# Retention phase rescheduled: per-head software pipeline, moved value projections and branch loads, new buffer counts

A Trainium2 kernel in Tile, reviewed for correctness before it was run.

## The reference

~~~python
import jax, jax.numpy as jnp
from jax import lax
import numpy as np
D_MODEL = 2048
BATCH = 1
SEQ = 512
DEPTH = 1
RET_HEADS = 8
RET_QK_DIM = 128
RET_V_DIM = 128
RET_QK_WIDTH = RET_HEADS * RET_QK_DIM
RET_WIDTH = RET_HEADS * RET_V_DIM
CONV_WIDTH = D_MODEL // 2
CONV_GROUPS = 8
CONV_K = 3
CHUNK = 128
N_BRANCH = 2
ROPE_BASE = 10000.0
EPS = 1e-6
COL_SIZES = (RET_QK_WIDTH, RET_QK_WIDTH, RET_WIDTH, RET_WIDTH,
             CONV_WIDTH, CONV_WIDTH, CONV_WIDTH, CONV_WIDTH,
             N_BRANCH * D_MODEL)
COL_SPLITS = tuple(int(c) for c in np.cumsum(COL_SIZES)[:-1])
IN_COLS = int(sum(COL_SIZES))
BRANCH_WIDTH = RET_WIDTH
kernel_name = "hybrid_retention_shortconv_gated_block"
def rmsnorm(x, gain):
    xf = x.astype(jnp.float32)
    y = xf * lax.rsqrt(jnp.mean(xf * xf, axis=-1, keepdims=True) + EPS)
    return (y * gain.astype(jnp.float32)).astype(x.dtype)
def rotary(x):
    s, dh = x.shape[1], x.shape[-1]
    pos = jnp.arange(s, dtype=jnp.float32)
    inv_freq = ROPE_BASE ** (-jnp.arange(0, dh, 2, dtype=jnp.float32) / dh)
    ang = pos[:, None] * inv_freq[None, :]
    cos = jnp.cos(ang)[None, :, None, :]
    sin = jnp.sin(ang)[None, :, None, :]
    xf = x.astype(jnp.float32)
    x1, x2 = jnp.split(xf, 2, axis=-1)
    return jnp.concatenate([x1 * cos - x2 * sin, x2 * cos + x1 * sin], axis=-1)
def retention_dir(q, k, v, log_gamma, strict):
    b, h, s, dk = q.shape
    dv = v.shape[-1]
    n = s // CHUNK
    qc = q.reshape(b, h, n, CHUNK, dk)
    kc = k.reshape(b, h, n, CHUNK, dk)
    vc = v.reshape(b, h, n, CHUNK, dv)
    pos = jnp.arange(CHUNK, dtype=jnp.float32)
    diff = pos[:, None] - pos[None, :]
    mask = (diff > 0) if strict else (diff >= 0)
    lg = log_gamma[:, None, None]
    decay = jnp.where(mask[None], jnp.exp(jnp.where(mask, diff, 0.0)[None] * lg), 0.0)
    scores = jnp.einsum('bhncd,bhnld->bhncl', qc, kc) * decay[None, :, None]
    intra = jnp.einsum('bhncl,bhnle->bhnce', scores, vc)
    k_w = jnp.exp((CHUNK - pos)[None, :] * log_gamma[:, None])
    kv = jnp.einsum('bhncd,hc,bhnce->bhnde', kc, k_w, vc)
    chunk_decay = jnp.exp(CHUNK * log_gamma)[None, :, None, None]
    def step(state, kv_n):
        return chunk_decay * state + kv_n, state
    _, states = lax.scan(step, jnp.zeros((b, h, dk, dv), jnp.float32), jnp.moveaxis(kv, 2, 0))
    states = jnp.moveaxis(states, 0, 2)
    q_w = jnp.exp(pos[None, :] * log_gamma[:, None])
    cross = jnp.einsum('bhncd,hc,bhnde->bhnce', qc, q_w, states)
    return (intra + cross).reshape(b, h, s, dv)
def bidirectional_retention(q, k, v, logit_fwd, logit_bwd):
    lg_f = jax.nn.log_sigmoid(logit_fwd.astype(jnp.float32))
    lg_b = jax.nn.log_sigmoid(logit_bwd.astype(jnp.float32))
    fwd = retention_dir(q, k, v, lg_f, strict=False)
    flip = lambda t: jnp.flip(t, axis=2)
    bwd = flip(retention_dir(flip(q), flip(k), flip(v), lg_b, strict=True))
    return fwd + bwd
def short_conv_centred(u, w):
    rhs = w[:, None, :].astype(u.dtype)
    return lax.conv_general_dilated(
        u, rhs, window_strides=(1,), padding=[(CONV_K // 2, CONV_K // 2)],
        dimension_numbers=('NWC', 'WIO', 'NWC'), feature_group_count=u.shape[-1])
def setup_inputs(seed: int = 0) -> dict:
    key = jax.random.key(seed)
    ks = jax.random.split(key, 12)
    f32 = jnp.float32
    x = jax.random.normal(ks[0], (BATCH, SEQ, D_MODEL), f32)
    norm_gain = 1.0 + 0.02 * jax.random.normal(ks[1], (DEPTH, D_MODEL), f32)
    w_in = jax.random.normal(ks[2], (DEPTH, D_MODEL, IN_COLS), f32) * D_MODEL ** -0.5
    base_logit = jnp.log(2.0 ** (5.0 + jnp.arange(RET_HEADS, dtype=f32)) - 1.0)
    decay_logit_fwd = base_logit[None] + 0.1 * jax.random.normal(ks[3], (DEPTH, RET_HEADS), f32)
    decay_logit_bwd = base_logit[None] + 0.1 * jax.random.normal(ks[4], (DEPTH, RET_HEADS), f32)
    ret_gn_gain = 1.0 + 0.02 * jax.random.normal(ks[5], (DEPTH, RET_WIDTH), f32)
    conv_w = jax.random.normal(ks[6], (DEPTH, CONV_K, CONV_WIDTH), f32) * CONV_K ** -0.5
    w_branch = jax.random.normal(ks[7], (DEPTH, N_BRANCH, BRANCH_WIDTH, D_MODEL), f32) * BRANCH_WIDTH ** -0.5
    w_out = jax.random.normal(ks[8], (DEPTH, D_MODEL, D_MODEL), f32) * D_MODEL ** -0.5
    final_gain = 1.0 + 0.02 * jax.random.normal(ks[9], (D_MODEL,), f32)
    return {"x": x, "norm_gain": norm_gain, "w_in": w_in,
            "decay_logit_fwd": decay_logit_fwd, "decay_logit_bwd": decay_logit_bwd,
            "ret_gn_gain": ret_gn_gain, "conv_w": conv_w, "w_branch": w_branch,
            "w_out": w_out, "final_gain": final_gain}
def reference(x, norm_gain, w_in, decay_logit_fwd, decay_logit_bwd, ret_gn_gain,
              conv_w, w_branch, w_out, final_gain):
    b, s, _ = x.shape
    for layer in range(DEPTH):
        h = rmsnorm(x, norm_gain[layer])
        proj = jnp.einsum('bsd,df->bsf', h, w_in[layer])
        q, k, v, g_ret, c_b, c_c, c_x, g_conv, merge_logits = jnp.split(proj, COL_SPLITS, axis=-1)
        q = rotary(q.reshape(b, s, RET_HEADS, RET_QK_DIM))
        k = rotary(k.reshape(b, s, RET_HEADS, RET_QK_DIM)) * (RET_QK_DIM ** -0.5)
        v = v.reshape(b, s, RET_HEADS, RET_V_DIM).astype(jnp.float32)
        to_bhsd = lambda t: jnp.transpose(t, (0, 2, 1, 3))
        o = bidirectional_retention(to_bhsd(q), to_bhsd(k), to_bhsd(v),
                                    decay_logit_fwd[layer], decay_logit_bwd[layer])
        o = jnp.transpose(o, (0, 2, 1, 3))
        o = o * lax.rsqrt(jnp.mean(o * o, axis=-1, keepdims=True) + EPS)
        o = o.reshape(b, s, RET_WIDTH) * ret_gn_gain[layer].astype(jnp.float32)
        branch_ret = (o * jax.nn.silu(g_ret.astype(jnp.float32))).astype(x.dtype)
        conv = short_conv_centred(c_c * c_x, conv_w[layer])
        branch_conv = c_b * conv * jax.nn.silu(g_conv)
        branches = jnp.stack([branch_ret, branch_conv], axis=2)
        up = jnp.einsum('bsnf,nfd->bsnd', branches, w_branch[layer])
        gates = jax.nn.sigmoid(merge_logits.reshape(b, s, N_BRANCH, D_MODEL))
        merged = jnp.sum(gates * up, axis=2)
        out = jnp.einsum('bsd,de->bse', merged, w_out[layer])
        x = x + out.astype(x.dtype)
    return rmsnorm(x, final_gain)
_drawn_inputs = setup_inputs
def setup_inputs(seed=0):
    import zlib
    import numpy as np
    out = dict(_drawn_inputs(seed))
    spreads = {}
    factors = {'norm_gain': 3.16, 'ret_gn_gain': 8.0, 'final_gain': 2.784}
    for name, (base, spread) in spreads.items():
        noise = np.random.default_rng([zlib.crc32(name.encode()), seed]).standard_normal(out[name].shape)
        drawn = base * np.exp(spread * noise) if base else spread * noise
        out[name] = __import__('jax').numpy.asarray(drawn.astype(out[name].dtype))
    for name, factor in factors.items():
        out[name] = (out[name] * factor).astype(out[name].dtype)
    return out
~~~

## The kernel before

This version passed the check below.

Parts that the change does not touch are left out, as marked.

~~~python
from contextlib import ExitStack
import numpy as np
import concourse.bass as bass
import concourse.tile as tile
from concourse import mybir
from concourse.masks import make_identity
from concourse._compat import with_exitstack
F32 = mybir.dt.float32
F32R = mybir.dt.float32r
I32 = mybir.dt.int32
AF = mybir.ActivationFunctionType
ALU = mybir.AluOpType
PSUM = bass.MemoryType.PSUM
P = 128
S = 512
D = 2048
H = 8
KT = D // P
NT = S // P
BW = 1024
EPS = 1e-6
TW = S + (NT - 1) * P
OFF = (NT - 1) * P
# ... lines 24 to 39 left out
):
# ... lines 41 to 43 left out
    const = ctx.enter_context(tc.tile_pool(name="const", bufs=1))
    big = ctx.enter_context(tc.tile_pool(name="big", bufs=1))
    tpp = ctx.enter_context(tc.tile_pool(name="tp", bufs=3, reuse_waits="tile"))
    WF = 7 * 256
    dr = ctx.enter_context(tc.tile_pool(name="dr", bufs=1, space=bass.MemoryType.DRAM))
    psx = ExitStack()
    pools = {"ps": psx.enter_context(tc.tile_pool(name="psA", bufs=2, space=PSUM))}
    def acc_tile():
        return pools["ps"].tile([P, 2, S], F32, name="acc", tag="acc")
    def T():
        return tpp.tile([P, 2, S], F32, name="T", tag="T")
    warm = const.tile([P, 1], F32, name="warm")
    nc.gpsimd.memset(warm, 0.0)
    nc.scalar.activation(warm, warm, AF.Copy)
    NG, GG, CW = KT, BW // P, 3 * BW // P
    NROW = GG + CW
    colp = const.tile([P, NG + NROW], F32, name="colp")
    lg = const.tile([P, 2, H], F32, name="lg")
    XC = D // S
    ssx = const.tile([P, NT, XC], F32, name="ssx")
    gate_d = dr.tile([2, KT, P, S], F32, name="gate_d")
    ret_d = dr.tile([GG, P, S], F32, name="ret_d")
    conv_d = dr.tile([GG, P, S], F32, name="conv_d")
    m1_d = dr.tile([KT, P, S], F32, name="m1_d")
    k_d = dr.tile([H, P, S], F32, name="k_d")
    q_d = dr.tile([H, P, S], F32, name="q_d")
    g_d = dr.tile([H, P, S], F32, name="g_d")
    v_d = dr.tile([H // 2, P, NT * 2 * P], F32, name="v_d")
    a21_d = dr.tile([2, KT // 2, P, 256], F32R, name="a21_d")
    hx = ExitStack()
    rsx = ExitStack()
    rsp = rsx.enter_context(tc.tile_pool(name="rsp", bufs=1, side="right", reuse_waits="tile"))
    rsrow = rsp.tile([P, S], F32, name="rsrow")
    rot = rsp.tile([P, 2, S], F32, name="rot")
    pools["wp"] = hx.enter_context(tc.tile_pool(name="wp", bufs=3, side="right", reuse_waits="tile"))
    RS = -8192.0
# ... lines 80 to 95 left out
    def load(pc, lo=0, hi=None):
        a, b = pc["dims"]
        if lo == 0:
            if pc.get("x4"):
                pc["F"] = fin["lr"].tile([P, WF], F32, name="raw", tag="raw4")
            else:
                pc["F"] = pools["wp"].tile([P, pools.get("WF", WF)], F32, name="raw", tag="raw", bufs=3)
            pc["raw"] = pc["F"][:, : a * b].rearrange("p (a b) -> p a b", a=a)
        pin(nc.sync.dma_start(out=pc["raw"][:, lo:hi], in_=pc["src"][:, lo:hi]))
    def split(pc, lo=0, hi=None):
        a, b = pc["dims"]
        if lo == 0:
            fl = []
            for n, k in (("whi", 3), ("wlo", 2)):
                if pc.get("last", 8) < 8 - k:
                    fl.append(fin[n][pc["last"]])
                else:
                    fl.append(pools["wp"].tile([P, pools.get("WF", WF)], F32R, name=n, tag=n, bufs=k))
            if pc.get("forms"):
                sums(pc)
                pc["w"] = fl
                split_to(fl[0], fl[1], pc["F"])
                return
            pc["w"] = [f[:, : a * b].rearrange("p (a b) -> p a b", a=a) for f in fl]
        split_to(pc["w"][0][:, lo:hi], pc["w"][1][:, lo:hi], pc["raw"][:, lo:hi])
    def sums(pc):
        f = pc["F"]
        low = f[:, 0:512].rearrange("p (r c x) -> p r c x", r=2, c=2)
        b12 = f[:, 512:1024].rearrange("p (r c x) -> p r c x", r=2, c=2)[:, :, 1, :]
        s = f[:, 1024:].rearrange("p (f r x) -> p f r x", f=3, r=2)
        b21, b22 = low[:, :, 0, :], low[:, :, 1, :]
        diag = bass.AP(b22.tensor, b22.offset, [b22.ap[0], [256, 2], [384, 2], [1, P]])
        both21 = b21.unsqueeze(2).broadcast_to([P, 2, 2, P])
        nc.vector.tensor_tensor(s[:, 0:2].rearrange("p f r x -> p r f x"), diag, both21, op=ALU.add)
        nc.vector.tensor_tensor(b21, s[:, 1], b22, op=ALU.add)
        nc.vector.tensor_tensor(s[:, 2], b21, b12, op=ALU.add)
    def split_to(hi, lo, src):
        pin(nc.scalar.activation(hi, src, AF.Copy))
        pin(nc.vector.tensor_tensor(lo, src, hi.bitcast(F32), op=ALU.subtract))
    def mm3(acc, l, r, start, stop, **kw):
        (lh, ll), (rh, rl) = l, r
        pin(nc.tensor.matmul(acc, lh, rh, start=start, stop=False, **kw))
        pin(nc.tensor.matmul(acc, lh, rl, start=False, stop=False, **kw))
        pin(nc.tensor.matmul(acc, ll, rh, start=False, stop=stop, **kw))
    background = []
    later = []
    def split_upto(n):
        while state["split"] < min(n, state["limit"]):
            split(pieces[state["split"]])
            state["split"] += 1
    def run(upto):
        while state["used"] < upto:
            i = state["used"]
            while state["loaded"] < min(i + 4, state["limit"]):
                load(pieces[state["loaded"]])
                state["loaded"] += 1
            split_upto(i + (3 if i >= XC - 1 else 1))
            pieces[i]["use"](pieces[i])
            state["used"] += 1
            for x in later:
                x[0] -= 1
            while later and later[0][0] < 0:
                later.pop(0)[1]()
            if background:
                for f in background.pop(0):
                    f()
    win = w_in[0].rearrange("(k p) c -> p k c", p=P)
    def group(src, nk, rhs, post, mid=None, ahead=None):
        st = {}
        for q in range(nk // 4):
            def use(pc, q=q):
                if q == 0:
                    st["acc"] = acc_tile()
                    if ahead:
                        ahead()
                wh, wl = pc["w"]
                first = bool(mid) and q == 0
                for n in range(8):
                        j, k = (n % 2, n // 2) if first else (n // 4, n % 4)
                        kt = 4 * q + k
                        c = slice(j * P, (j + 1) * P)
                        for t, r in rhs(kt):
                            mm3(
                                st["acc"][:, j, t : t + r.shape[2]],
                                (wh[:, k, c], wl[:, k, c]),
# ... lines 181 to 184 left out
                            )
                        if n == 1 and mid:
                            mid(q)
                if q == nk // 4 - 1:
                    post(st["acc"])
            pieces.append({"dims": (4, 256), "src": src[:, 4 * q : 4 * q + 4, :], "use": use})
    def group_s(src, post):
        st = {}
# ... lines 193 to 197 left out
        for q in range(KT // 4):
            def use(pc, q=q):
                if q == 0:
                    tiles = [fin["p4"].tile([P, 2, S], F32, name="acc", tag="acc") for _ in range(2)]
                    st["acc"] = tiles if state["banks"] else tiles[::-1]
                    state["banks"] += 1
                for n, (bank, half, b, a) in enumerate(order):
                    acc = st["acc"][bank // 2][:, bank % 2, half * 256 : half * 256 + 256]
                    for r in range(2):
                        x = token_form(a, q + 4 * r)
                        mm3(
                            acc,
                            [weight_form(w, b, r) for w in pc["w"]],
                            (x[:, 0], x[:, 1]),
                            q == 0 and r == 0 and n in seen,
                            q == KT // 4 - 1 and r == 1,
                            skip_group_check=True,
                        )
                if q == KT // 4 - 1:
                    post(combine(*st["acc"]))
            rows = src.rearrange("p (i q) c -> p i q c", q=4)[:, :, q, :]
            pieces.append({"dims": (4, 256), "src": rows, "use": use, "forms": True})
    def weight_form(w, name, r):
        at = {"v": 0, "b22": 128, "b11": 512, "b12": 640}
        if name in at:
            o = 256 * r + at[name]
        else:
            o = 1024 + 256 * "zuw".index(name) + 128 * r
        return w[:, o : o + 128]
    def token_form(name, j):
        if name in ("a11", "a12", "a22"):
            return h_part(j + 8 * (name[2] == "1"), 256 * (name[1] == "2"))
        i = ("d6", "d4", "a1", "a7").index(name)
        return part["forms"][j % 4][:, :, j // 4, i, :]
    def combine(x, y):
        t = T()
        flat = t.rearrange("p j (i s) -> p (j i) s", i=2)
        halves = lambda v: v.rearrange("p (i s) -> p i s", i=2)
        o = state["banks"] % 2 * 2 * S
        s, d = [halves(fin["sd"][:, o + i * S : o + i * S + S]) for i in range(2)]
# ... lines 238 to 244 left out
        nc.vector.tensor_tensor(flat[:, 0:4:3, :], d, halves(y[:, 1, :]), op=ALU.add)
        return t
    def token_forms(j):
        f4 = T().rearrange("p k (i s) -> p (k i) s", i=2)
        add = lambda o, x: nc.vector.tensor_tensor(o, x[:, 0].bitcast(F32), x[:, 1].bitcast(F32), op=ALU.add)
        for n, (kt, t) in enumerate(((8 + j, 0), (8 + j, 256))):
            add(f4[:, n], h_part(kt, t))
# ... lines 252 to 258 left out
        split_to(fm[:, 0, j // 4], fm[:, 1, j // 4], g)
    def group_tok(src, post):
        st = {}
        for q in range(KT // 4):
            def use(pc, q=q):
                if q == 0:
# ... lines 265 to 267 left out
                for t in range(NT):
                    for k in range(4):
# ... lines 270 to 272 left out
                        mm3(
                            av[:, t, :],
                            (x[:, 0, c], x[:, 1, c]),
                            (wh[:, k, :], wl[:, k, :]),
                            kt == 0 and t % 2 == 0,
                            kt == KT - 1,
                            skip_group_check=True,
                        )
                if q == KT // 4 - 1:
                    post(st["acc"])
            pieces.append({"dims": (4, 256), "src": src[:, 4 * q : 4 * q + 4, :], "use": use})
    h1 = big.tile([P, 2, KT // 2, S], F32R, name="h1", tag="h1")
    h00 = big.tile([P, 2, KT // 2, 256], F32R, name="h00", tag="h00")
    hold = {}
    def h_part(kt, t):
        j = kt % 8
        if kt < 8:
            return h1[:, :, j, t : t + 256]
        return hold["h10"](j) if t else h00[:, :, j, :]
    def h_rows(kt):
        if kt < 8:
            return [(0, h1[:, :, kt, :])]
        return [(0, h_part(kt, 0)), (256, h_part(kt, 256))]
    part = {}
    rps = {}
    def tmp(n="tmp"):
        return rps["sb"].tile([P, S], F32, name=n, tag="tmp", bufs=5)
    xst = ExitStack()
    xp = xst.enter_context(tc.tile_pool(name="xp", bufs=2, side="right", reuse_waits="tile"))
    rows = xp.tile([NROW, P], F32, name="rows", bufs=1)
    grow = xp.tile([NG, P], F32, name="grow", bufs=1)
    nc.scalar.dma_start(out=grow, in_=norm_gain[0].rearrange("(a p) -> a p", p=P))
    lraw = xp.tile([P, 2, H], F32, name="lraw", bufs=1)
    ident = xp.tile([P, P], F32, name="ident", bufs=1)
    make_identity(nc, ident)
    onesf = xp.tile([P, P], F32, name="onesf", bufs=1)
    nc.gpsimd.memset(onesf, 1.0 / P)
    xb = [xp.tile([P, 2, NT, S], F32, name=f"xb{i}", tag="xb") for i in range(2)]
    xc = [xb[c // 2][:, c % 2] for c in range(XC)]
    def load_x(c, lo=0, hi=S):
        for t in range(NT):
            pin(nc.sync.dma_start(out=xc[c][:, t, lo:hi], in_=xs[t][:, c * S + lo : c * S + hi]))
    def split_k(k):
        if k % 2:
            split(pieces[0], k - 1, k + 1)
    def transpose_x(c, then=None):
        for k in range(NT):
            kt = c * NT + k
            pt = xps.tile([P, S], F32, name="xtp")
# ... lines 322 to 334 left out
    def square_x(c):
        for t in range(NT):
            junk = xp.tile([P, S], F32, name="junk", tag="junk")
# ... lines 338 to 343 left out
    def rms_x():
        a = const.tile([P, NT], F32, name="msx")
        nc.vector.tensor_reduce(a, ssx, axis=mybir.AxisListType.X, op=ALU.add)
        nc.vector.tensor_scalar(a, a, 1.0 / D, EPS, op0=ALU.mult, op1=ALU.add)
        rs = const.tile([P, NT], F32, name="rsx")
# ... lines 349 to 352 left out
        sp = xps.tile([P, S], F32, name="xtp")
# ... lines 354 to 359 left out
        for i in range(2):
            nc.vector.tensor_tensor(rot[:, i, :], rot[:, i, :], rsrow, op=ALU.mult)
        return rs
    def log_decays():
        l16 = lraw.rearrange("p a h -> p (a h)")
# ... lines 365 to 384 left out
    def both(row):
        return row.unsqueeze(1).broadcast_to([P, 2, S])
    def pair(d, i):
        return d[2 * i : 2 * i + 2].rearrange("d p s -> p d s")
    def rotary_post(d, i):
        def post(acc):
            if "rs" not in rps:
                rps["rs"] = rms_x()
            sw = T()
            r = T() if acc.tensor.name.startswith("acc") else acc
            nc.scalar.activation(sw[0:64], acc[64:128], AF.Copy)
            nc.scalar.activation(sw[64:128], acc[0:64], AF.Copy)
# ... lines 397 to 399 left out
            nc.gpsimd.dma_start(out=pair(d, i), in_=r)
        return post
    def v_post(i):
        def post(acc):
            v = T().rearrange("p a b -> p (a b)")
            av = acc.rearrange("p b (u c) -> p (b u) c", u=2)
            for t in range(NT):
                nc.scalar.activation(v[:, t * 256 : t * 256 + 256], av[:, t, :], AF.Copy, scale=rps["rs"][:, t : t + 1])
            nc.gpsimd.dma_start(out=v_d[i], in_=v)
        return post
    def g_post(i):
        def post(t):
# ... lines 412 to 414 left out
            for j in range(2):
                c = colp[:, NG + 2 * i + j : NG + 2 * i + j + 1]
                nc.vector.scalar_tensor_tensor(sg[:, j], t[:, j], c, sg[:, j], op0=ALU.mult, op1=ALU.mult)
            nc.gpsimd.dma_start(out=pair(g_d, i), in_=sg)
        return post
    SCALE = float(np.float32(P) ** np.float32(-0.5))
    def decay_table(h):
        tb = rps["sb"].tile([P, TW], F32, name="tb", bufs=1)
        dist = rps["dist"]
        nc.vector.tensor_scalar(tb, dist, lg[:, 1, h : h + 1], None, op0=ALU.mult)
        nc.vector.scalar_tensor_tensor(tb, dist, lg[:, 0, h : h + 1], tb, op0=ALU.mult, op1=ALU.min)
        nc.scalar.activation(tb, tb, AF.Exp)
        heads[h]["tb"] = tb
    def score(h, m):
        hd = heads[h]
        (qh, ql), (kh, kl) = hd["q"], hd["k"]
        sp = rps["p"].tile([P, S], F32, name="sp", tag="sp")
        c = slice(m * P, (m + 1) * P)
        mm3(sp, (kh[:, c], kl[:, c]), (qh, ql), True, True)
        s = tmp()
        o0 = OFF - m * P
        nc.vector.scalar_tensor_tensor(s, sp, SCALE, hd["tb"][:, o0 : o0 + S], op0=ALU.mult, op1=ALU.mult)
        sh = rps["sb"].tile([P, S], F32R, name="sh", bufs=3)
        sl = rps["sb"].tile([P, S], F32R, name="sl", bufs=3)
        split_to(sh, sl, s)
        hd["s", m] = (sh, sl)
    def outp(h, m):
        hd = heads[h]
        if m == 0:
            hd["o"] = rps["p"].tile([P, S], F32, name="op", tag="op")
        vh, vl = hd["v"]
        mm3(hd["o"], (vh[:, m, h % 2, :], vl[:, m, h % 2, :]), hd["s", m], m == 0, m == NT - 1)
    def square(h):
        hd = heads[h]
        sq = tmp()
        nc.scalar.activation(sq, hd["o"], AF.Square)
        sh = rps["sb"].tile([P, S], F32R, name="sh", bufs=3)
        sl = rps["sb"].tile([P, S], F32R, name="sl", bufs=3)
        nc.vector.tensor_copy(sh, sq)
        nc.vector.tensor_tensor(sl, sq, sh.bitcast(F32), op=ALU.subtract)
        hd["sq"] = (sh, sl)
    def rms_o(h):
        hd = heads[h]
        sh, sl = hd["sq"]
        mp = rps["p"].tile([P, S], F32, name="sp", tag="sp")
        ones = rps["ones"]
        nc.tensor.matmul(mp, ones, sh, start=True, stop=False)
        nc.tensor.matmul(mp, ones, sl, start=False, stop=True)
        a = tmp()
        nc.vector.tensor_scalar(a, mp, EPS, None, op0=ALU.add)
        y = tmp()
        nc.scalar.activation(y, a, AF.Ln)
        nc.scalar.activation(y, y, AF.Exp, scale=-0.5)
        hd["a"], hd["y"] = a, y
    def finish(h):
        hd = heads[h]
        a, y = hd["a"], hd["y"]
        t = tmp()
        nc.vector.scalar_tensor_tensor(t, y, -0.5, y, op0=ALU.mult, op1=ALU.mult)
        nc.vector.tensor_tensor(t, t, a, op=ALU.mult)
# ... lines 475 to 477 left out
        if h < 4:
            nc.gpsimd.dma_start(out=ret_d[h], in_=y)
        else:
            split_to(rps["br0"][:, 0, h], rps["br0"][:, 1, h], y)
    def fetch(i):
        v = T()
        nc.gpsimd.dma_start(out=v.rearrange("p a b -> p (a b)"), in_=v_d[i])
        heads[2 * i, "v"] = v
    def split_v(i):
        sb = rps["sb"]
        v = heads[2 * i, "v"].rearrange("p a (t e) -> p (a t) e", t=4)
        hi = sb.tile([P, NT, 2, P], F32R, name="vh", bufs=1)
        lo = sb.tile([P, NT, 2, P], F32R, name="vl", bufs=1)
        split_to(hi.rearrange("p t j e -> p (t j) e"), lo.rearrange("p t j e -> p (t j) e"), v)
        for h in (2 * i, 2 * i + 1):
            heads.setdefault(h, {})["v"] = (hi, lo)
    def fetch_head(h):
        hd = heads.setdefault(h, {})
        for n, d in (("k", k_d), ("q", q_d)):
            hd[n + "f"] = rps["sb"].tile([P, S], F32, name="st", tag="st", bufs=2)
            nc.gpsimd.dma_start(out=hd[n + "f"], in_=d[h])
    def split_head(h):
        hd = heads[h]
        for n in ("k", "q"):
            hi = rps["sb"].tile([P, S], F32R, name=n + "h")
            lo = rps["sb"].tile([P, S], F32R, name=n + "l")
            split_to(hi, lo, hd[n + "f"])
            hd[n] = (hi, lo)
    def fetch_g(h):
        heads[h]["g"] = rps["sb"].tile([P, S], F32, name="g", tag="g", bufs=1)
        nc.gpsimd.dma_start(out=heads[h]["g"], in_=g_d[h])
    def open_branch():
        br0 = rps["br0"] = big.tile([P, 2, GG, S], F32R, name="br0", tag="h1")
        brs[0] = lambda kt: [(0, br0[:, :, kt, :])]
        for i in range(2):
            load_branch(0, i)
    def retention_program():
        L = lambda f, *v: (lambda: f(*v))
        steps = [[] for _ in range(6 * (H // 2) + 3)]
        for i in range(H // 2):
            a, b = 2 * i, 2 * i + 1
            own = [
                [L(split_v, i), L(split_head, a), L(decay_table, a), L(fetch_head, b)],
                [L(score, a, 0), L(score, a, 1)],
                [L(outp, a, 0), L(outp, a, 1), L(score, a, 2), L(score, a, 3), L(fetch_g, a)],
                [L(outp, a, 2), L(outp, a, 3), L(square, a), L(split_head, b), L(decay_table, b)],
                [L(score, b, 0), L(score, b, 1), L(rms_o, a)] + ([L(fetch, i + 1), L(fetch_head, a + 2)] if b + 1 < H else []),
                [L(outp, b, 0), L(outp, b, 1), L(score, b, 2), L(score, b, 3), L(finish, a), L(fetch_g, b)],
                [L(outp, b, 2), L(outp, b, 3), L(square, b)],
                [L(rms_o, b)],
                [L(finish, b)],
            ]
            for k, s in enumerate(own):
                steps[6 * i + k] += s
        steps[16].insert(0, open_branch)
        n = 21
        return [[]] + [sum(steps[k * len(steps) // n : (k + 1) * len(steps) // n], []) for k in range(n)]
    hTf = h_rows
    def cols(base, i):
        return win[:, :, base + 256 * i : base + 256 * i + 256]
    for i in range(4):
        kp = rotary_post(k_d, i)
        if i == 0:
            kl = lambda acc, kp=kp: background.extend([[], [lambda: kp(acc)]])
            group(cols(BW, i), KT, hTf, kl, mid_x)
        else:
            group(cols(BW, i), KT, hTf, kp)
    for i in range(2):
        group_tok(cols(2 * BW, i), v_post(i))
    n_a = len(pieces)
    wb = [w_branch[0, n].rearrange("(k p) c -> p k c", p=P) for n in range(2)]
    def gate_post(i):
        n, d = i // 8, i % 8
        def post(t):
            nc.vector.tensor_tensor(t, t, both(rsrow), op=ALU.mult)
            nc.scalar.activation(t, t, AF.Sigmoid)
            nc.gpsimd.dma_start(out=pair(gate_d[n], d), in_=t)
        return post
    cs = {}
    def conv_posts(i):
        def cc_post(t):
            cs["u"] = t
        def cx_post(t):
            u = cs["u"]
            nc.vector.tensor_tensor(u, u, t, op=ALU.mult)
            rs2 = T()[:, 0, :]
            nc.vector.tensor_tensor(rs2, rsrow, rsrow, op=ALU.mult)
            nc.vector.tensor_tensor(u, u, both(rs2), op=ALU.mult)
            y = cs["y"] = t
            for j in range(2):
                col = [colp[:, NG + GG + k * GG + 2 * i + j : NG + GG + k * GG + 2 * i + j + 1] for k in range(3)]
# ... lines 569 to 580 left out
        def cg_post(t):
# ... lines 582 to 586 left out
            nc.gpsimd.dma_start(out=conv_d[2 * i : 2 * i + 2].rearrange("d p s -> p d s"), in_=t)
        return ((1, cc_post), (2, cx_post), (0, cb_post), (3, cg_post))
    others = [(cols(0, i), rotary_post(q_d, i)) for i in range(4)] + [(cols(3 * BW, i), g_post(i)) for i in range(4)]
    others += [(cols(8 * BW, i), gate_post(i)) for i in list(range(8, 16)) + list(range(8))]
    for i in range(BW // 256):
        for n, (off, post) in enumerate(conv_posts(i)):
            group_s(cols((4 + off) * BW, i), post)
            for _ in range((1, 2, 1, 2)[n]):
                group_s(*others.pop(0))
    assert not others
    n_s = len(pieces)
    for i in range(n_a + 4, n_s, 4):
        pieces[i]["x4"] = True
    mT = []
    ms = {}
    def load_gate(i):
        g = T()
        nc.gpsimd.dma_start(out=g, in_=pair(gate_d[1], i))
        ms["g", i] = g
    def conv_up_post(i):
        def post(acc):
            t = ms["g", i]
            nc.vector.tensor_tensor(t, acc, t, op=ALU.mult)
            nc.gpsimd.dma_start(out=pair(m1_d, i), in_=t)
        return post
    def slot(n, i):
        return rps["stg"][:, n, i % 2]
    def load_merge(i):
        nc.gpsimd.dma_start(out=slot(0, i), in_=pair(gate_d[0], i))
        nc.gpsimd.dma_start(out=slot(1, i), in_=pair(m1_d, i))
    def ret_up_post(i):
        def post(acc):
            t = slot(0, i)
            nc.vector.tensor_tensor(t, acc, t, op=ALU.mult)
            nc.vector.tensor_tensor(t, t, slot(1, i), op=ALU.add)
            k = slice(2 * i, 2 * i + 2)
            split_to(mT[0][:, k, :], mT[1][:, k, :], t)
            if i + 2 < D // 256:
                load_merge(i + 2)
        return post
    def up_group(n, i, post):
        c = slice(i * 256, (i + 1) * 256)
        if n == 1:
            ahead = lambda: load_gate(i)
            group(wb[n][:, :, c], BW // P, lambda kt: brs[n](kt), post, ahead=ahead)
        else:
            group(wb[n][:, :, c], BW // P, lambda kt: brs[n](kt), post)
    for n in range(2):
        up_group(1, n, conv_up_post(n))
    for i in range(2, 4):
        group_tok(cols(2 * BW, i), v_post(i))
        up_group(1, i, conv_up_post(i))
    for i in range(4, 8):
        up_group(1, i, conv_up_post(i))
    n_r = len(pieces)
    for i in range(D // 256):
        up_group(0, i, ret_up_post(i))
    n_up = len(pieces)
    def load_branch(n, i):
        d = (ret_d, conv_d)[n]
        t = T()
        nc.gpsimd.dma_start(out=t, in_=pair(d, i))
        k = slice(2 * i, 2 * i + 2)
        hi, lo = (bt[i][:, 0], bt[i][:, 1]) if n else (rps["br0"][:, 0, k, :], rps["br0"][:, 1, k, :])
        split_to(hi, lo, t)
    wo = w_out[0].rearrange("(k p) c -> p k c", p=P)
    NE = D // S
    def out_tile(e, t, acc, c0=0, w=S):
        c = slice(e * S + c0, e * S + c0 + w)
        y = fin["y"][t]
        nc.vector.tensor_tensor(y[:, c], acc, y[:, c], op=ALU.add)
        i = e + (c0 > 0)
        junk = fin["pool"].tile([P, S], F32, name="junk", tag="junk", bufs=1)
        nc.scalar.activation(junk[:, :w], y[:, c], AF.Square, accum_out=fin["ss"][:, t, i : i + 1])
        a = fin["a"][:, t : t + 1]
        if c.stop < D:
            nc.vector.tensor_scalar(a, fin["ss"][:, t, i : i + 1], 1.0 / D, EPS if i == 0 else a, op0=ALU.mult, op1=ALU.add)
            nc.gpsimd.tensor_tensor(y[:, c], y[:, c], fin["g"][:, c], op=ALU.mult)
            return
        nc.vector.tensor_scalar(a, fin["ss"][:, t, i : i + 1], 1.0 / D, a, op0=ALU.mult, op1=ALU.add)
        rs = fin["rs"][:, t : t + 1]
        rsqrt_col(fin["pool"], a, rs, fin["t"][:, t : t + 1])
        def put(lo, hi):
            nc.sync.dma_start(out=outs[t][:, lo:hi], in_=y[:, lo:hi])
        k = [0, 384, 768, 1280, D]
        nc.scalar.activation(y[:, k[0] : k[1]], y[:, k[0] : k[1]], AF.Copy, scale=rs)
# ... lines 673 to 680 left out
    def out_group(e):
        st, cut = {}, []
        last = e == NE - 1
        for q in range(KT // 2):
            def use(pc, q=q):
                if q == 0 and not last:
                    pool = fin["ps2"] if e % 2 == 0 else pools["ps"]
                    st["acc"] = [pool.tile([P, 2, S], F32, name="acc", tag="acc") for _ in range(2)]
                st[q] = pc["w"]
                if not last:
                    for t in range(NT):
                        for k in range(2):
                            kt = 2 * q + k
                            c = slice(t * P, (t + 1) * P)
                            mm3(
# ... lines 696 to 698 left out
                                kt == 0,
                                kt == KT - 1,
                            )
                    if q == KT // 2 - 1:
                        for t in range(NT):
                            out_tile(e, t, st["acc"][t // 2][:, t % 2, :])
                elif q == KT // 2 - 1:
                    for t in range(NT):
                        c = slice(t * P, (t + 1) * P)
                        w = S if t < NT - 1 else S // 2
                        for b in range(S // w):
                            acc = acc_tile()
                            f = slice(b * w, (b + 1) * w)
                            for kt in range(KT):
                                wh, wl = st[kt // 2]
                                mm3(
# ... lines 715 to 717 left out
                                    kt == 0,
                                    kt == KT - 1,
                                )
                            out_tile(e, t, acc[:, 0, :w], b * w, w)
            pc = {"dims": (2, S), "src": wo[:, 2 * q : 2 * q + 2, e * S : (e + 1) * S], "use": use}
            if last:
                pc["last"] = q
            cut.append(pc)
        return cut
    NX = 5
    cuts = [out_group(e) for e in range(NE)]
    for e in range(NE - 1):
        for q, pc in enumerate(cuts[e]):
            pieces.append(pc)
            if e == NE - 2 and 1 <= q <= NX:
                pieces.append(cuts[-1][q - 1])
    pieces.extend(cuts[-1][NX:])
    state["limit"] = n_s
    h10x = ExitStack()
    h10p = h10x.enter_context(tc.tile_pool(name="h10", bufs=1, reuse_waits="tile"))
    h10 = h10p.tile([P, 2, KT // 2, 256], F32R, name="h10")
    hold["h10"] = lambda j: h10[:, :, j, :]
    load_x(0, 0, S // 2)
    load(pieces[0], 0, 2)
# ... lines 742 to 744 left out
    ps_x = tc.tile_pool(name="xps", bufs=4, space=PSUM)
    xps = ps_x.__enter__()
    for _ in range(3):
        cp = xps.tile([P, S], F32, name="xtp")
        for t in range(NT):
            pin(nc.tensor.transpose(cp[:, t * P : (t + 1) * P], ident, ident))
    cp = xps.tile([P, S], F32, name="xtp")
# ... lines 752 to 765 left out
    run(XC - 1)
    split_upto(XC + 1)
    square_x(XC - 1)
    run(XC)
    state["full"] = True
    run(XC + 1)
    cp = xps.tile([P, S], F32, name="xtp")
    nc.tensor.transpose(cp[:, :NROW], rows, ident[:NROW, :NROW])
    nc.vector.tensor_copy(colp[:, NG:], cp[:, :NROW])
    log_decays()
    ps_x.__exit__(None, None, None)
    xst.close()
    for z in range(2):
        nc.gpsimd.dma_start(out=a21_d[z].rearrange("j p s -> p j s"), in_=h10[:, z])
    fms = ExitStack()
    fm = [
        fms.enter_context(tc.tile_pool(name=f"fm{i}", bufs=1, side="right", reuse_waits="tile")).tile(
            [P, 2, 2, 4, 256], F32R, name="fm"
        )
        for i in (3, 2, 1, 0)
    ]
    part["forms"] = fm[::-1]
    for j in range(KT // 2):
        background.extend([[lambda j=j: token_forms(j)], []])
    run(n_a)
    while background:
        for f in background.pop(0):
            f()
    psx.close()
    h10x.close()
    with tc.tile_pool(name="p4", bufs=4, space=PSUM) as p4:
        fin["p4"] = p4
        lr = ctx.enter_context(tc.tile_pool(name="lr", bufs=1, reuse_waits="tile"))
        fin["lr"] = lr
        fin["sd"] = lr.tile([P, 2 * WF], F32, name="sd", tag="ev")
        run(n_s)
    fms.close()
    hx.close()
    pools["ps"] = ctx.enter_context(tc.tile_pool(name="psR", bufs=2, space=PSUM))
    pools["wp"] = ctx.enter_context(tc.tile_pool(name="wpR", bufs=3, reuse_waits="tile"))
    pools["WF"] = 1024
    bbx = ExitStack()
    bb = bbx.enter_context(tc.tile_pool(name="bb", bufs=1, reuse_waits="tile"))
    bt = [bb.tile([P, 2, 2, S], F32R, name=f"b{i}") for i in range(4)]
    brs[1] = lambda kt: [(0, bt[kt // 2][:, :, kt % 2, :])]
    state["limit"] = len(pieces)
    for _ in range(3):
        load(pieces[state["loaded"]])
        state["loaded"] += 1
    for i in range(4):
        load_branch(1, i)
    split_upto(n_s + 2)
    while later:
        later.pop(0)[1]()
    rsx.close()
    ha = lr.tile([P, 2, 7, 256], F32R, name="h10", tag="ev")
    hb = lr.tile([P, WF], F32R, name="h10b", tag="raw4")
    hb = hb[:, :512].rearrange("p (z j s) -> p z j s", z=2, j=1)
    hold["h10"] = lambda j: hb[:, :, 0] if j == 7 else ha[:, :, j]
    for z in range(2):
        nc.gpsimd.dma_start(out=ha[:, z], in_=a21_d[z, 0:7].rearrange("j p s -> p j s"))
        nc.gpsimd.dma_start(out=hb[:, z], in_=a21_d[z, 7:8].rearrange("j p s -> p j s"))
    ret = ExitStack()
    rps["sb"] = ret.enter_context(tc.tile_pool(name="ret", bufs=2, side="right", reuse_waits="tile"))
    rps["p"] = ret.enter_context(tc.tile_pool(name="rps", bufs=2, space=PSUM))
    dist = rps["dist"] = rps["sb"].tile([P, TW], F32, name="dist", bufs=1)
    ones = rps["ones"] = rps["sb"].tile([P, P], F32R, name="ones", bufs=1)
    onesf = rps["sb"].tile([P, P], F32, name="onesf", bufs=1)
    nc.gpsimd.memset(onesf, 1.0 / P)
    nc.vector.tensor_copy(ones, onesf)
    nc.gpsimd.iota(dist, pattern=[[1, TW]], base=-OFF, channel_multiplier=-1, allow_small_or_imprecise_dtypes=True)
    fetch(0)
    fetch_head(0)
    background.extend(retention_program())
    run(n_r - 2)
    while background:
        for f in background.pop(0):
            f()
    rps["stg"] = big.tile([P, 2, 2, 2, S], F32, name="stg", tag="h00")
    for i in range(2):
        load_merge(i)
    run(n_r)
    ret.close()
    bbx.close()
    mp = ctx.enter_context(tc.tile_pool(name="mp", bufs=1, side="right", reuse_waits="tile"))
    mTb = mp.tile([P, 2, KT, S], F32R, name="mT")
    mT.extend([mTb[:, 0], mTb[:, 1]])
    run(n_up)
    fp = ctx.enter_context(tc.tile_pool(name="fin", bufs=1, reuse_waits="tile"))
    fin["pool"] = fp
    fin["ps2"] = ctx.enter_context(tc.tile_pool(name="ps2", bufs=2, space=PSUM))
    y = big.tile([P, NT, D], F32, name="y", tag="h1")
    fin["y"] = [y[:, t] for t in range(NT)]
    fin["g"] = big.tile([P, D], F32, name="fgain", tag="h00")
    wx = lr.tile([P, 2 * WF], F32R, name="whi", tag="ev")
    wy = lr.tile([P, WF], F32R, name="whi3", tag="raw4")
    fin["whi"] = [wx[:, 1024 * i : 1024 * i + 1024] for i in range(3)] + [wy[:, :1024]] + [fp.tile([P, 1024], F32R, name="whi4")]
    fin["wlo"] = [tpp.tile([P, 1024], F32R, name="wlo", tag="T") for _ in range(3)]
    fin["wlo"] += [fp.tile([P, 1024], F32R, name=f"wlo{i}") for i in range(3)]
    fin["ss"] = fp.tile([P, NT, NE + 1], F32, name="fss")
    for n in ("a", "rs", "t"):
        fin[n] = fp.tile([P, NT], F32, name=f"f{n}")
    nc.gpsimd.dma_start(out=fin["g"], in_=final_gain.partition_broadcast(P))
    nc.gpsimd.tensor_scalar(fin["g"], fin["g"], 1.0 / RS, None, op0=ALU.mult)
    for t in range(NT):
        nc.gpsimd.dma_start(out=fin["y"][t], in_=xs[t])
    run(len(pieces))
_INS = [
    "x", "norm_gain", "w_in", "decay_logit_fwd", "decay_logit_bwd", "ret_gn_gain",
    "conv_w", "w_branch", "w_out", "final_gain",
]
_OUTS = [((1, 512, 2048), "float32")]
def _rope():
    inv = np.float32(10000.0) ** (-np.arange(0, P, 2, dtype=np.float32) / np.float32(P))
    ang = inv[:, None] * np.arange(S, dtype=np.float32)[None, :]
    c, s = np.cos(ang), np.sin(ang)
    return np.stack([np.concatenate([c, c]), np.concatenate([-s, s])]).astype(np.float32)
def kernel(**inputs):
    import concourse.bacc as _bacc
# ... lines 885 to 890 left out
    for name, a in zip(_INS + ["rope"], given):
        arrays[f"in_{name}_dram"] = a
        args.append(nc.dram_tensor(f"in_{name}_dram", a.shape, _mybir.dt.from_np(a.dtype), kind="ExternalInput").ap())
    for i, (shape, dtype) in enumerate(_OUTS):
        dt = _mybir.dt.from_np(np.dtype(dtype))
        args.append(nc.dram_tensor(f"out_{i}_dram", shape, dt, kind="ExternalOutput").ap())
    with _tile.TileContext(nc) as tc:
        hybrid_block_kernel(tc, *args)
    r = _run(nc, [arrays], core_ids=[0])
    got = tuple(r.results[0][f"out_{i}_dram"] for i in range(len(_OUTS)))
    return got[0]
~~~

## The change

The change replaces the two-heads-at-a-time retention program with a uniform pipeline in which each head starts three steps after the previous one and one step runs after each weight piece. One value-projection group moves out of the first phase into the retention phase, giving 28 pieces to cover the 28 steps left after the prologue. The conv branch loads become background steps. Buffering shifts from the split q/k tiles to the split score tiles at no net SBUF cost.

~~~diff
--- before.py
+++ after.py
@@ -137,9 +137,8 @@
         pin(nc.tensor.matmul(acc, lh, rh, start=start, stop=False, **kw))
         pin(nc.tensor.matmul(acc, lh, rl, start=False, stop=False, **kw))
         pin(nc.tensor.matmul(acc, ll, rh, start=False, stop=stop, **kw))
     background = []
-    later = []
     def split_upto(n):
         while state["split"] < min(n, state["limit"]):
             split(pieces[state["split"]])
             state["split"] += 1
@@ -151,12 +150,8 @@
                 state["loaded"] += 1
             split_upto(i + (3 if i >= XC - 1 else 1))
             pieces[i]["use"](pieces[i])
             state["used"] += 1
-            for x in later:
-                x[0] -= 1
-            while later and later[0][0] < 0:
-                later.pop(0)[1]()
             if background:
                 for f in background.pop(0):
                     f()
     win = w_in[0].rearrange("(k p) c -> p k c", p=P)
@@ -433,10 +428,10 @@
         mm3(sp, (kh[:, c], kl[:, c]), (qh, ql), True, True)
         s = tmp()
         o0 = OFF - m * P
         nc.vector.scalar_tensor_tensor(s, sp, SCALE, hd["tb"][:, o0 : o0 + S], op0=ALU.mult, op1=ALU.mult)
-        sh = rps["sb"].tile([P, S], F32R, name="sh", bufs=3)
-        sl = rps["sb"].tile([P, S], F32R, name="sl", bufs=3)
+        sh = rps["sb"].tile([P, S], F32R, name="sh", bufs=5)
+        sl = rps["sb"].tile([P, S], F32R, name="sl", bufs=5)
         split_to(sh, sl, s)
         hd["s", m] = (sh, sl)
     def outp(h, m):
         hd = heads[h]
@@ -447,10 +442,10 @@
     def square(h):
         hd = heads[h]
         sq = tmp()
         nc.scalar.activation(sq, hd["o"], AF.Square)
-        sh = rps["sb"].tile([P, S], F32R, name="sh", bufs=3)
-        sl = rps["sb"].tile([P, S], F32R, name="sl", bufs=3)
+        sh = rps["sb"].tile([P, S], F32R, name="sh", bufs=5)
+        sl = rps["sb"].tile([P, S], F32R, name="sl", bufs=5)
         nc.vector.tensor_copy(sh, sq)
         nc.vector.tensor_tensor(sl, sq, sh.bitcast(F32), op=ALU.subtract)
         hd["sq"] = (sh, sl)
     def rms_o(h):
@@ -498,10 +493,10 @@
             nc.gpsimd.dma_start(out=hd[n + "f"], in_=d[h])
     def split_head(h):
         hd = heads[h]
         for n in ("k", "q"):
-            hi = rps["sb"].tile([P, S], F32R, name=n + "h")
-            lo = rps["sb"].tile([P, S], F32R, name=n + "l")
+            hi = rps["sb"].tile([P, S], F32R, name=n + "h", bufs=1)
+            lo = rps["sb"].tile([P, S], F32R, name=n + "l", bufs=1)
             split_to(hi, lo, hd[n + "f"])
             hd[n] = (hi, lo)
     def fetch_g(h):
         heads[h]["g"] = rps["sb"].tile([P, S], F32, name="g", tag="g", bufs=1)
@@ -512,27 +507,29 @@
         for i in range(2):
             load_branch(0, i)
     def retention_program():
         L = lambda f, *v: (lambda: f(*v))
-        steps = [[] for _ in range(6 * (H // 2) + 3)]
-        for i in range(H // 2):
-            a, b = 2 * i, 2 * i + 1
+        steps = [[] for _ in range(3 * H + 5)]
+        for h in range(H):
+            i = h // 2
             own = [
-                [L(split_v, i), L(split_head, a), L(decay_table, a), L(fetch_head, b)],
-                [L(score, a, 0), L(score, a, 1)],
-                [L(outp, a, 0), L(outp, a, 1), L(score, a, 2), L(score, a, 3), L(fetch_g, a)],
-                [L(outp, a, 2), L(outp, a, 3), L(square, a), L(split_head, b), L(decay_table, b)],
-                [L(score, b, 0), L(score, b, 1), L(rms_o, a)] + ([L(fetch, i + 1), L(fetch_head, a + 2)] if b + 1 < H else []),
-                [L(outp, b, 0), L(outp, b, 1), L(score, b, 2), L(score, b, 3), L(finish, a), L(fetch_g, b)],
-                [L(outp, b, 2), L(outp, b, 3), L(square, b)],
-                [L(rms_o, b)],
-                [L(finish, b)],
+                [L(split_head, h), L(decay_table, h)] + ([L(fetch_head, h + 1)] if h + 1 < H else []),
+                [L(score, h, 0), L(score, h, 1)],
+                [L(score, h, 2), L(score, h, 3), L(fetch_g, h)],
+                [L(outp, h, 0), L(outp, h, 1)],
+                [L(outp, h, 2), L(outp, h, 3), L(square, h)],
+                [],
+                [L(rms_o, h)],
+                [L(finish, h)],
             ]
+            if h % 2 == 0:
+                own[1].insert(0, L(split_v, i))
+            elif h + 1 < H:
+                own[1].append(L(fetch, i + 1))
             for k, s in enumerate(own):
-                steps[6 * i + k] += s
-        steps[16].insert(0, open_branch)
-        n = 21
-        return [[]] + [sum(steps[k * len(steps) // n : (k + 1) * len(steps) // n], []) for k in range(n)]
+                steps[3 * h + k] = s + steps[3 * h + k] if k == 3 else steps[3 * h + k] + s
+        steps[17].insert(0, open_branch)
+        return steps
     hTf = h_rows
     def cols(base, i):
         return win[:, :, base + 256 * i : base + 256 * i + 256]
     for i in range(4):
@@ -541,10 +538,9 @@
             kl = lambda acc, kp=kp: background.extend([[], [lambda: kp(acc)]])
             group(cols(BW, i), KT, hTf, kl, mid_x)
         else:
             group(cols(BW, i), KT, hTf, kp)
-    for i in range(2):
-        group_tok(cols(2 * BW, i), v_post(i))
+    group_tok(cols(2 * BW, 0), v_post(0))
     n_a = len(pieces)
     wb = [w_branch[0, n].rearrange("(k p) c -> p k c", p=P) for n in range(2)]
     def gate_post(i):
         n, d = i // 8, i % 8
@@ -630,14 +626,14 @@
             ahead = lambda: load_gate(i)
             group(wb[n][:, :, c], BW // P, lambda kt: brs[n](kt), post, ahead=ahead)
         else:
             group(wb[n][:, :, c], BW // P, lambda kt: brs[n](kt), post)
+    group_tok(cols(2 * BW, 1), v_post(1))
     for n in range(2):
         up_group(1, n, conv_up_post(n))
     for i in range(2, 4):
         group_tok(cols(2 * BW, i), v_post(i))
-        up_group(1, i, conv_up_post(i))
-    for i in range(4, 8):
+    for i in range(2, 8):
         up_group(1, i, conv_up_post(i))
     n_r = len(pieces)
     for i in range(D // 256):
         up_group(0, i, ret_up_post(i))
@@ -784,9 +780,9 @@
         )
         for i in (3, 2, 1, 0)
     ]
     part["forms"] = fm[::-1]
-    for j in range(KT // 2):
+    for j in (0, 4, 1, 5, 2, 6, 3, 7):
         background.extend([[lambda j=j: token_forms(j)], []])
     run(n_a)
     while background:
         for f in background.pop(0):
@@ -811,13 +807,9 @@
     state["limit"] = len(pieces)
     for _ in range(3):
         load(pieces[state["loaded"]])
         state["loaded"] += 1
-    for i in range(4):
-        load_branch(1, i)
     split_upto(n_s + 2)
-    while later:
-        later.pop(0)[1]()
     rsx.close()
     ha = lr.tile([P, 2, 7, 256], F32R, name="h10", tag="ev")
     hb = lr.tile([P, WF], F32R, name="h10b", tag="raw4")
     hb = hb[:, :512].rearrange("p (z j s) -> p z j s", z=2, j=1)
@@ -835,17 +827,22 @@
     nc.vector.tensor_copy(ones, onesf)
     nc.gpsimd.iota(dist, pattern=[[1, TW]], base=-OFF, channel_multiplier=-1, allow_small_or_imprecise_dtypes=True)
     fetch(0)
     fetch_head(0)
-    background.extend(retention_program())
+    steps = retention_program()
+    for f in steps.pop(0):
+        f()
+    for i in range(4):
+        steps[i // 2].append(lambda i=i: load_branch(1, i))
+    background.extend(steps)
     run(n_r - 2)
-    while background:
-        for f in background.pop(0):
-            f()
     rps["stg"] = big.tile([P, 2, 2, 2, S], F32, name="stg", tag="h00")
     for i in range(2):
         load_merge(i)
     run(n_r)
+    while background:
+        for f in background.pop(0):
+            f()
     ret.close()
     bbx.close()
     mp = ctx.enter_context(tc.tile_pool(name="mp", bufs=1, side="right", reuse_waits="tile"))
     mTb = mp.tile([P, 2, KT, S], F32R, name="mT")
~~~

## The check

The check is the build for the chip, then a run in the instruction-level simulator with its race detector on. The run must end, and the outputs must be finite and agree with the reference within bounds. The ways it can end:

A. it passes
B. a data race: two accesses to the same memory (SBUF, PSUM or DRAM) that nothing orders, a PSUM bank conflict among them
C. a semaphore race: a wait that different increments can meet, or an increment or clear that is not ordered with a wait and can change what the wait sees
D. deadlock or hang: instructions wait on each other for ever, whether the build finds the cycle, the simulator stops, or the run times out
E. NaN or inf turns up in an output or on the way
F. wrong values: finite, but they differ from the reference by more than the check allows
G. a read of memory that was never written or still holds another tile's data, or an access out of bounds
H. the build refuses the kernel: no space, an operand or instruction that the hardware rules do not allow, or a check of the builder such as low-precision accumulation
I. the chip stops the program with an error

## The review, before the run

**Piece and step counts.** `group_tok` makes KT//4 = 4 pieces and an `up_group` makes 8//4 = 2. Counted from `n_s`, the retention phase is:
- v1: pieces 0–3
- up0 and up1: pieces 4–7
- v2: pieces 8–11
- v3: pieces 12–15
- up2 to up7: pieces 16–27

There are 3·8+5 = 29 steps. Step 0 runs at once through `steps.pop(0)`, so step s runs after piece s−1. `background` is empty beforehand, because it was drained before `psx.close()`. All 28 remaining steps finish inside `run(n_r)`.

**v_d, the least trusted place.** `v_post(i)` writes `v_d[i]` in the last piece of its group, and `fetch(i)` reads it back. The reads come from `own[1].append(L(fetch, i + 1))` at odd h, which is step 3h+1.
- h=1: `fetch(1)` is step 4, after piece 3. `v_post(1)` ran in piece 3, so this is just in time.
- h=3: `fetch(2)` is step 10, after piece 9. `v_post(2)` runs only in piece 11, so the read is issued two pieces before the write.
- h=5: `fetch(3)` is step 16, after piece 15. `v_post(3)` ran in piece 15, so this is just in time.

Tile orders conflicting accesses as the code issues them. It therefore makes the later write of `v_d[2]` wait for the early read, and cannot turn the pair around. Nothing else writes `v_d[2]`: the first phase now computes only `v_post(0)`.

The DMA thus copies never-written DRAM, which the simulator fills with NaN. `split_v(2)` at step 13 takes that T tile into `vh`/`vl` for heads 4 and 5. If the run got that far, NaN would go from there to `br0`, the ret-branch up-projection and every output row. In the old order `v_post(2)` ran in piece 7 and `fetch(2)` after piece 9, so it was safe. The new order puts v1 in front of both up groups, with v2 still behind them, and so pushes v2 too late.

**g, bufs=1.** `fetch_g(h+1)` is step 3h+5, while `finish(h)` reads the old g at step 3h+7. The new tile's first write must wait for that release. `finish(h)` does not depend on `fetch_g(h+1)`, and other ready work may pass it, so there is no cycle. Some deadlock risk remains because `pin` is not shown.

**sh/sl, bufs=5.** Peak live is `square(h-1)` plus four score tiles, exactly 5. `outp(h,0)`, `outp(h,1)` and `rms_o(h-1)` free slots in step 3h+3, before `square(h)` in step 3h+4. Safe.

**kh/kl/qh/ql, bufs=1.** The last score of head h is step 3h+2 and `split_head(h+1)` is step 3h+3. Safe.

**tb and vh/vl.** `decay_table(h+1)` follows the last score of head h. `split_v` stands after the previous head's `outp(.,3)` within the same step. Safe.

**SBUF space.** Four more 2 KiB score slots are matched by four fewer q/k slots. Net zero.

**PSUM.** `psR` takes 4 banks and `sp` and `op` take 2 each, 8 in all. `op(h+2)` starts at step 3h+9, after `finish(h)` at 3h+7. Safe.

**br0 over h1.** `open_branch` at step 17 runs after piece 16, past the last `group_tok` read in piece 15. `finish(3)` at step 16 has already issued its `ret_d[3]` write. `finish(4)` at step 19 finds `br0` open. Safe.

**Conv branch.** `load_branch(1, i)` runs after pieces 0 and 1, and the first read of `bt` is piece 4. Safe.

**stg over h00.** It is first written after piece 25, when `h00` is dead. `m1_d` rows for groups 0 and 1 are written by then. Safe.

**First phase.** `n_a` is now 20. The eight `token_forms` run after pieces 5, 7, …, 19, all before the group_s phase. The `x4` loads still start at `n_a + 4`, once `lr` exists. Removing the empty `later` list has no effect.

The early `fetch(2)` is a definite read of unwritten memory. The remaining doubt is whether the tool names the unwritten read or the NaN it carries.

A 3%, B 2%, C 1%, D 6%, E 34%, F 4%, G 48%, H 2%, I 0%.

Forecast: G

## The result

The version produced NaN or inf.

~~~text
NonfiniteError: v_d_82 has 131072 nan elements, 100%
~~~

## The repair

A later version passed the same check. Against the failing version:

~~~diff
--- before.py
+++ after.py
@@ -622,22 +622,21 @@
         return post
     def up_group(n, i, post):
         c = slice(i * 256, (i + 1) * 256)
         if n == 1:
             ahead = lambda: load_gate(i)
             group(wb[n][:, :, c], BW // P, lambda kt: brs[n](kt), post, ahead=ahead)
         else:
             group(wb[n][:, :, c], BW // P, lambda kt: brs[n](kt), post)
     group_tok(cols(2 * BW, 1), v_post(1))
-    for n in range(2):
-        up_group(1, n, conv_up_post(n))
-    for i in range(2, 4):
-        group_tok(cols(2 * BW, i), v_post(i))
+    for i in range(2):
+        up_group(1, i, conv_up_post(i))
+        group_tok(cols(2 * BW, i + 2), v_post(i + 2))
     for i in range(2, 8):
         up_group(1, i, conv_up_post(i))
     n_r = len(pieces)
     for i in range(D // 256):
         up_group(0, i, ret_up_post(i))
     n_up = len(pieces)
     def load_branch(n, i):
         d = (ret_d, conv_d)[n]
         t = T()
~~~

## Why

**The fault.** One value projection is read back from DRAM before the code that stores it has been issued. Two changed pieces of the schedule disagree:
- `own[1].append(L(fetch, i + 1))`, which sets when a head pair's v is fetched.
- The loop `for i in range(2, 4):`, whose `group_tok(cols(2 * BW, i), v_post(i))` now stands behind the moved `group_tok(cols(2 * BW, 1), v_post(1))` as well as both `up_group(1, n, conv_up_post(n))` calls.

**Pieces, counted from `n_s`.** `group_tok` makes KT // 4 = 4 pieces and an `up_group` makes 2. The failing order is:
- v1: pieces 0–3
- up0: pieces 4–5
- up1: pieces 6–7
- v2: pieces 8–11
- v3: pieces 12–15

`post` runs only in a group's last piece, so `v_post(2)` issues its write of `v_d[2]` in piece 11.

**Steps.** Step 0 is run directly by `steps.pop(0)`. `run` then pops one step after each piece's `use`, so step s follows piece s − 1. The fetches stand at step 3h + 1 for odd h:
- `fetch(1)`, h = 1: step 4, after piece 3. `v_post(1)` ran in piece 3.
- `fetch(2)`, h = 3: step 10, after piece 9. `v_post(2)` comes in piece 11.
- `fetch(3)`, h = 5: step 16, after piece 15. `v_post(3)` ran in piece 15.

Only `fetch(2)` is early. Tile takes its dependencies from code order. It therefore sees a read of `v_d[2]` followed by a later write, and makes the write wait for the read. It cannot supply the missing order.

**The message.** `v_d[i]` is [128, NT·2·P] = 128 × 1024 = 131072 elements, exactly the count reported. The whole of `v_d` would be four times that. So `131072 nan elements, 100%` describes one slice, entirely NaN, and the count above leaves only index 2. No other line writes that slice, and the simulator fills unwritten memory with NaN. The tool names `v_d` itself, so the NaN was caught in the DRAM tensor and not further down in `br0` or an output.

**Why the earlier kernel passed.** There v2 was pieces 4–7, so `v_post(2)` ran in piece 7. `fetch(2)` was step 10 of 27 folded into 21 buckets, which put it after piece 9.

**The repair.** It interleaves the groups: `up_group(1, i, …)` and then `group_tok(cols(2 * BW, i + 2), v_post(i + 2))`. The order becomes v1 0–3, up0 4–5, v2 6–9, up1 10–11, v3 12–15. `v_post(2)` now runs in piece 9. Step 10 runs in the same trip of `run`, after `pieces[i]["use"](pieces[i])`, so the write is issued first and Tile orders the read behind it. This cures the fault; it does not hide it. Nothing pre-fills `v_d` and no check is relaxed.

The total of pieces is unchanged, and v1 and v3 stay where they were. All three in-phase fetches now follow their stores with no piece to spare.

**What has nothing to do with it.** The new `bufs` counts for `sh`, `sl` and the split q/k tiles, the removal of `later`, the `token_forms` order, the moved `load_branch` calls and the later drain of `background` all remain in the version that passed.

**Not settled.** The message gives neither the slice index nor the instruction. Index 2 follows from the count and from a repair that shifts only v2 and up1.

## On a chip

Yes, by the code: the read of `v_d[2]` is issued before its only write and the write waits for it, so heads 4 and 5 would compute with whatever bytes that DRAM held. Nothing shown says what those bytes would be on a chip, and they need not be NaN, so the harm could be finite wrong values.

## The review in hindsight

The review found the cause and chose another letter, G at 48% against E at 34%. The deciding step was to give every piece and every step a number and compare them: "`v_post(2)` runs only in piece 11, so the read is issued two pieces before the write." Its point that Tile "cannot turn the pair around" closed the escape that synchronisation might save it.

The letter went wrong at the end: "The remaining doubt is whether the tool names the unwritten read or the NaN it carries." The review had already written that never-written DRAM is something "the simulator fills with NaN". `v_d` is a single tile of its own name in the `bufs=1` DRAM pool, never released and reused, so it held no earlier tile's data. It is DRAM read as `F32`, not SBUF or PSUM. That left the NaN as the likelier thing to be reported.

## What to carry to other kernels

When a schedule is rebuilt from two interleaved lists, number both and check each store-and-reload pair through DRAM: the store must be issued before the load in code order. Tile orders conflicting accesses as the code issues them, so a load placed too early becomes a read that the store politely waits for. Checking the first and last pair is not enough; here three fetches were in the phase and only the middle one was early. An element count in a NaN report can be matched against the size of one slice to narrow down the access.
